# A change to a kernel

A Trainium2 kernel in raw Bass. Each change is traced through the code before it is run; then its result is given, and at the end why.

## The inputs

From the reference program:

~~~python
D_MODEL = 2048
BATCH = 1
SEQ = 256
DEPTH = 2
MEM_LEN = 256
HEAD_DIM = 128
RET_HEADS = 4
RET_WIDTH = RET_HEADS * HEAD_DIM
RET_CHUNK = 128
MLA_HEADS = 4
MLA_NOPE = 128
MLA_ROPE = 64
MLA_V = 128
MLA_Q_RANK = 384
MLA_KV_RANK = 128
MLA_WIDTH = MLA_HEADS * MLA_V
ATTN_BLOCK = 128
MLSTM_HEADS = 4
MLSTM_WIDTH = MLSTM_HEADS * HEAD_DIM
MLSTM_CHUNK = 128
CONV_WIDTH = 4
MEM_HEADS = 4
MEM_WIDTH = MEM_HEADS * HEAD_DIM
MIX_WIDTH = RET_WIDTH + MLA_WIDTH + MLSTM_WIDTH + MEM_WIDTH
ROPE_THETA = 10000.0
LN_EPS = 1e-5
RMS_EPS = 1e-6
DEEPNORM_ALPHA = (2 * DEPTH) ** 0.25
DEEPNORM_BETA = (8 * DEPTH) ** -0.25
IN_SPLITS = (RET_WIDTH, RET_WIDTH, RET_WIDTH,
             MLA_Q_RANK, MLA_KV_RANK, MLA_ROPE,
             MLSTM_WIDTH, MLSTM_WIDTH, MLSTM_WIDTH,
             MLSTM_HEADS, MLSTM_HEADS,
             MEM_WIDTH,
             MIX_WIDTH)
IN_WIDTH = sum(IN_SPLITS)
kernel_name = "hymba_ret_mla_mlstm_deepnorm"
_drawn_inputs = setup_inputs
def setup_inputs(seed: int = 0) -> dict:
    key = jax.random.key(seed)
    ks = jax.random.split(key, 24)
    f32 = jnp.float32
    def nrm(k, shape, std):
        return jax.random.normal(k, shape, f32) * std
    def gain(k, shape):
        return 1.0 + 0.02 * jax.random.normal(k, shape, f32)
    L = DEPTH
    return {
        "x": nrm(ks[0], (BATCH, SEQ, D_MODEL), 1.0),
        "mem": nrm(ks[1], (BATCH, MEM_LEN, D_MODEL), 1.0),
        "positions": jnp.tile(jnp.arange(SEQ, dtype=jnp.int32)[None, :], (BATCH, 1)),
        "w_in": nrm(ks[2], (L, D_MODEL, IN_WIDTH), D_MODEL ** -0.5),
        "ret_norm_g": gain(ks[3], (L, RET_WIDTH)),
        "mla_q_norm_g": gain(ks[4], (L, MLA_Q_RANK)),
        "mla_w_uq": nrm(ks[5], (L, MLA_Q_RANK, MLA_HEADS * (MLA_NOPE + MLA_ROPE)), MLA_Q_RANK ** -0.5),
        "mla_kv_norm_g": gain(ks[6], (L, MLA_KV_RANK)),
        "mla_w_ukv": nrm(ks[7], (L, MLA_KV_RANK, MLA_HEADS * (MLA_NOPE + MLA_V)), MLA_KV_RANK ** -0.5),
        "ml_conv_w": nrm(ks[8], (L, CONV_WIDTH, MLSTM_WIDTH), CONV_WIDTH ** -0.5),
        "ml_conv_b": nrm(ks[9], (L, MLSTM_WIDTH), 0.02),
        "ml_w_q": nrm(ks[10], (L, MLSTM_HEADS, HEAD_DIM, HEAD_DIM), HEAD_DIM ** -0.5),
        "ml_w_k": nrm(ks[11], (L, MLSTM_HEADS, HEAD_DIM, HEAD_DIM), HEAD_DIM ** -0.5),
        "ml_i_bias": nrm(ks[12], (L, MLSTM_HEADS), 0.1),
        "ml_f_bias": jnp.linspace(3.0, 6.0, MLSTM_HEADS, dtype=f32)[None, :] + nrm(ks[13], (L, MLSTM_HEADS), 0.1),
        "ml_skip": gain(ks[14], (L, MLSTM_WIDTH)),
        "ml_norm_g": gain(ks[15], (L, MLSTM_WIDTH)),
        "w_mem_kv": nrm(ks[16], (L, D_MODEL, 2 * MEM_WIDTH), D_MODEL ** -0.5),
        "w_out": nrm(ks[17], (L, MIX_WIDTH, D_MODEL), DEEPNORM_BETA * MIX_WIDTH ** -0.5),
        "ln_g": gain(ks[18], (L, D_MODEL)),
        "ln_b": nrm(ks[19], (L, D_MODEL), 0.02),
    }
def setup_inputs(seed=0):
    import zlib
    import numpy as np
    out = dict(_drawn_inputs(seed))
    spreads = {}
    factors = {'mem': 3.695,
     'ret_norm_g': 8.0,
     'mla_q_norm_g': 8.0,
     'mla_kv_norm_g': 8.0,
     'ml_conv_b': 8.0,
     'ml_i_bias': 64.0,
     'ml_skip': 23.343,
     'ml_norm_g': 8.0,
     'w_mem_kv': 3.553}
    for name, (base, spread) in spreads.items():
        noise = np.random.default_rng([zlib.crc32(name.encode()), seed]).standard_normal(out[name].shape)
        drawn = base * np.exp(spread * noise) if base else spread * noise
        out[name] = __import__('jax').numpy.asarray(drawn.astype(out[name].dtype))
    for name, factor in factors.items():
        out[name] = (out[name] * factor).astype(out[name].dtype)
    return out
~~~

## The kernel

This version passes the check below. Parts that the changes do not touch are left out, as marked.

~~~python
from contextlib import ExitStack
import numpy as np
import concourse.bass as bass
from concourse import mybir
F32 = mybir.dt.float32
F32R = mybir.dt.float32r
I32 = mybir.dt.int32
ALU = mybir.AluOpType
ACT = mybir.ActivationFunctionType
AX = mybir.AxisListType
P = 128
DEPTH = 2
D_MODEL = 2048
SEQ = 256
MEM_LEN = 256
HEADS = 4
HD = 128
NOPE, ROT = 128, 64
QRANK, KVRANK = 384, 128
TAPS = 4
NT = SEQ // P
# ... lines 22 to 36 left out
SMALL = AKV_W - KVRANK
C_GATE, C_CQ = ROT, ROT + 2 * HEADS
# ... lines 39 to 42 left out
CHUNKS = [("memv", W, "tok"), ("memk", W, "tok"), *_halves("lx", "cq"),
# ... lines 44 to 49 left out
CI = {c[0]: i for i, c in enumerate(CHUNKS)}
# ... lines 51 to 54 left out
SPAN = [KT // 2 if layout == "feat" else KT for _, _, layout in CHUNKS]
WIDTH = [2 * w if layout == "feat" else w for _, w, layout in CHUNKS]
# ... lines 57 to 68 left out
C_RETG, C_CG, C_CONVW, C_CONVB, C_SKIP, C_MLG, C_IB, C_FB = 0, 4, 8, 24, 28, 32, 36, 37
C_LNG, C_LNB = 38, 38 + KT
NCOLS = 38 + 2 * KT
# ... lines 72 to 78 left out
LATER_PE, LATER_ACT, LATER_DVE = {}, {}, {}
def _put(table, slot, *step):
    table.setdefault(slot, []).append(step)
for _j in range(8):
    _put(LATER_PE, 18 + _j // 2 * 4, "xT", _j)
for _h in range(HEADS):
    _put(PE_AT, (71, 75, 81, 87)[_h], "mem_scores", _h)
    _put(PE_AT, 156, "mla_scores", _h)
# ... lines 87 to 93 stand in the diff
        (138, "mla_qn", 0), (138, "mla_qn", 1), (142, "mla_v", 0), (142, "mla_v", 1),
        (190, "mla_out", 0), (190, "ret_scores", 0), (190, "ret_scores", 1),
        (200, "ret_out", 0), (200, "mla_out", 1), (200, "ret_scores", 2), (200, "ret_scores", 3),
        (208, "ret_out", 1)]:
    _put(PE_AT, _s, *_step)
NBANK = 4
ACT_AT = {}
for _j in range(8):
    _put(LATER_ACT, 8 + 3 * _j // 2, "normalise", _j)
    _put(LATER_ACT, 23 + _j // 2 * 4 + _j % 2, "x_hi", _j)
    _put(FIRST_ACT, 15 + 2 * _j, "x_hi", _j)
    if _j:
        _put(FIRST_ACT, 2 * _j - 1, "m_hi", _j + 1)
_put(FIRST_ACT, 0, "m_hi", 1)
_put(FIRST_ACT, 44, "rotary", 0)
for _h in range(HEADS):
    _put(ACT_AT, (78, 82, 88, 94)[_h], "mem_exp", _h)
    _put(ACT_AT, (102, 103, 110, 111)[_h], "mem_pT", _h)
    _put(ACT_AT, (163, 166, 175, 178)[_h], "mla_exp", _h)
for _s, *_step in [
# ... lines 114 to 117 left out
        (65, "silu_conv", 0), (66, "silu_conv", 1), (62, "cq", 0), (70, "cq", 1), (84, "akv", 0), (85, "akv", 1),
        (77, "ml_fold", 0), (95, "ml_q", 0), (96, "ml_q", 1),
# ... lines 120 to 123 left out
        (145, "mla_v", 0), (147, "mla_v", 1), (150, "qrT", 0), (151, "kpeT", 0),
# ... lines 125 to 129 left out
    _put(ACT_AT, _s, *_step)
DVE_AT = {}
for _j in range(8):
    _put(LATER_DVE, (24, 26, 28, 30, 32, 34, 37, 38)[_j], "x_lo", _j)
    _put(FIRST_DVE, 16 + 2 * _j, "x_lo", _j)
    _put(FIRST_DVE, 22 + 2 * _j, "angles", _j)
# ... lines 136 to 143 stand in the diff
    _put(DVE_AT, (81, 85, 93, 97)[_h], "turn_head", "mem", _h)
    _put(DVE_AT, (103, 104, 111, 112)[_h], "lo", "mem_pT", _h)
    _put(DVE_AT, (161, 164, 173, 176)[_h], "mla_max", _h)
    _put(DVE_AT, (165, 168, 177, 180)[_h], "mla_norm", _h)
    _put(DVE_AT, (166, 169, 178, 181)[_h], "turn_head", "mla", _h)
for _s, *_step in [
        (20, "memv", 0), (22, "memv", 1),
        (36, "turn", "memk"), (211, "turn", "z3"), (228, "turn", "z2"), (45, "joined", "lx", 0), (53, "joined", "lx", 1),
        (61, "joined", "cq", 0), (69, "joined", "cq", 1),
        (237, "joined", "z1_", 0), (245, "joined", "z1_", 1),
        (110, "mem_out", 0), (118, "mem_out", 1),
# ... lines 155 to 161 stand in the diff
        (127, "ml_out", 0), (128, "ml_out", 1), (132, "ml_out", 2), (134, "ml_out", 3),
        (136, "cell_gate", 0), (137, "cell_gate", 1), (139, "cell_stats", 0), (140, "cell_stats", 1),
        (142, "cell_norm", 0), (144, "cell_norm", 1), (145, "turn", "cell"),
        (137, "q_rope", 0), (138, "q_rope", 1), (139, "turn_rotary", 0),
        (162, "cellT", 0), (168, "cellT", 1),
        (148, "rope_rq", 0), (150, "rope_rq", 1), (152, "turn", "rq"),
        (170, "rope_rk", 0), (171, "rope_rk", 1), (174, "turn", "rk"),
        (194, "mla_out", 0), (204, "mla_out", 1),
        (193, "ret_weigh", 0), (195, "ret_weigh", 1), (203, "ret_weigh", 2), (205, "ret_weigh", 3),
        (206, "ret_stats", 0), (208, "ret_norm", 0), (212, "ret_stats", 1), (214, "ret_norm", 1), (215, "ret_gate", 0), (216, "turn", "ret"),
# ... lines 172 to 175 left out
    _put(DVE_AT, _s, *_step)
TURNS = ("c", "cell", "rq", "rk", "ret", "rot", "mla0", "mla1", "memk", "z3", "z2", "mem0", "mem1")
TURN_COLS = {n: 6 * P if n == "rot" or n[:3] == "mla" else 4 * SEQ for n in TURNS}
# ... lines 179 to 185 left out
for _n, _t in enumerate(KEPT_SLOTS):
    _put(LATER_ACT, _t, "kept_hi", _n)
    _put(LATER_DVE, _t + 1, "kept_lo", _n)
for _k in range(3):
    _put(ACT_AT, 45 + _k, "wuq", _k)
    _put(DVE_AT, 46 + _k, "lo", "wuq", _k)
_put(ACT_AT, 125, "cqT", 0)
_put(DVE_AT, 129, "lo", "cqT", 0)
# ... lines 194 to 221 left out
class Signal:
    def __init__(self, sem, per_layer, before=0, step=1):
        self.sem, self.per_layer, self.before, self.step = sem, per_layer, before, step
    def at(self, layer, i):
        return layer * (self.per_layer * self.step) + (self.before + i + 1) * self.step
def build_trunk(nc, a, out):
    ctx = ExitStack()
    with ctx:
        def sb(name, shape, dt=F32):
            return ctx.enter_context(nc.sbuf_tensor(name, shape, dt))
        def signal(name, per_layer, before=0, step=1):
            return Signal(ctx.enter_context(nc.semaphore(name)), per_layer, before, step)
# ... lines 234 to 257 left out
        cols, stats = sb("cols", [P, NCOLS]), sb("stats", [P, 8, 6])
# ... lines 259 to 261 left out
        qr = sb("qr", [P, NT, HEADS * ROT])
        qrT = sb("qrT", [P, 2, SEQ])
# ... lines 264 to 272 left out
        small = sb("small", [P, NT, SMALL])
# ... lines 274 to 299 left out
        row = [B[6][0:HEADS, r * SEQ:(r + 1) * SEQ] for r in range(4)]
# ... lines 301 to 303 left out
        cT = B[8][:, 0:1024].rearrange("p (j t) -> p j t", j=4)
# ... lines 305 to 341 left out
        early = [Br[i][:, :].rearrange("p (a k t) -> p a k t", a=2, k=2) for i in (1, 2, 3, 0)]
        def y_part(part, j):
# ... lines 344 to 349 stand in the diff
        tri, big = const[:, K_TRI:K_TRI + TRI], const[:, K_BIG:K_BIG + TRI]
        acc = ctx.enter_context(nc.psum_tensor("acc", [P, 2, 2, 512], F32))
        work = ctx.enter_context(nc.psum_tensor("work", [P, NBANK, 512], F32))
        raw_full = [signal(f"raw_full{s}", PAIRS // RAW, step=16) for s in range(RAW)]
# ... lines 354 to 360 left out
        job_done = signal("job_done", 0)
        bank_read = [signal(f"bank_read{b}", 0, before=1) for b in range(NBANK)]
        memb_in = [signal(f"mem_in{q}", 0, step=16) for q in range(len(MEM_PIECES))]
        rotary_in, ident_in, const_in = (signal(n, 0, step=16) for n in ("rotary_in", "ident_in", "const_in"))
        x_in = [signal(f"x_in{cb}", 0, step=16) for cb in range(4)]
        kept_in = [signal(f"kept_in{q}", 0, step=16) for q in range(4)]
        kept_hi, kept_lo, gb0_free = signal("kept_hi", 0), signal("kept_lo", 0), signal("gb0_free", 0)
        raw_head = signal("raw_head", 0, step=16)
        head_hi, head_lo = signal("head_hi", 0), signal("head_lo", 0)
        xT_in = [signal(f"xT_in{q}", 0, step=16) for q in range(4)]
# ... lines 371 to 373 left out
        cols_in = signal("cols_in", 1, step=16)
        lw_in = signal("lw_in", 1, step=16)
        mlaw_in = signal("mlaw_in", 2, step=16)
        gb0_in, gb_in = signal("gb0_in", 0, step=16), signal("gb_in", 0, step=16)
# ... lines 378 to 382 left out
        conv_done, xc_done = signal("conv_done", 1), signal("xc_done", 2)
        lx_pad = signal("lx_pad", 1)
# ... lines 385 to 391 stand in the diff
        gap_done, decay_done = signal("gap_done", 4), signal("decay_done", 4)
        max_done, exp_done, prob_done = signal("max_done", 8), signal("exp_done", 4), signal("prob_done", 8)
# ... lines 394 to 405 left out
        turn_out = {n: signal(f"turn_out_{n}", 1, step=16) for n in TURNS}
        turn_in = {n: signal(f"turn_in_{n}", 1, step=64) for n in TURNS}
# ... lines 408 to 414 left out
        stored = signal("stored", 0, step=16)
# ... lines 416 to 418 left out
        def stand_alone(eng):
            eng.sem_inc(alone.sem, 1)
# ... lines 421 to 431 left out
        def bank(l, job):
            return work[:, bank_of(l, job)[0], :]
        def wait_job(eng, l, *jobs):
            eng.wait_ge(job_done.sem, job_done.at(0, max(JOB[(l, *job)] for job in jobs)))
# ... lines 436 to 442 left out
        def free_bank(l, *job):
            return bank_read[bank_of(l, job)[0]].sem
# ... lines 445 to 451 left out
        def wait_acc_read(eng, l, c, halves=2):
            n, p = acc_turn(l, c)
            eng.wait_ge(acc_read[p].sem, acc_read[p].at(0, 2 * n + halves - 1))
        def acc_sem(l, name):
            return acc_read[acc_turn(l, CI[name])[1]].sem
# ... lines 457 to 473 left out
        def operand(l, name, i):
# ... lines 475 to 479 left out
            if name == "cqT":
                return cT[:, 0:3, :], uq_high(l)[1], uq_low[1], uq_split.sem
            if name == "ckvT":
                return cT[:, 3, :], ckvp[0], ckvp[1], kv_split.sem
# ... lines 484 to 505 left out
        def _(sp):
            for l in range(DEPTH):
                for m in range(PAIRS):
# ... lines 509 to 519 left out
                    if m == 4:
                        sp.dma_start(cols[:, :], a["cols"][l:l + 1, :].rearrange("o (p n) -> p (o n)", p=P))\
# ... lines 522 to 529 left out
                    if l == 0 and m == 14:
                        sp.dma_start(ident, a["ident"]).then_inc(ident_in.sem, 16)
# ... lines 532 to 548 left out
                    if l == 1 and m == 32:
                        wait_chunk(sp, l, CI["memk"])
                        sp.dma_start(gb0_place[:, :], a["gb"][0:1, :].partition_broadcast(P).rearrange("p o n -> p (o n)"))\
                          .then_inc(gb0_in.sem, 16)
# ... lines 553 to 560 stand in the diff
                    if m == 57:
                        sp.wait_ge(mrow_out.sem, mrow_out.at(l, 0))
                        wait_job(sp, l, ("ml_q", 1))
                        sp.dma_start(B[3][:, 0:1024], a["mrow"].rearrange("h t -> (h t)").partition_broadcast(P))\
                          .then_inc(mrow_in.sem, 16)
                    if m in TURN_OUT_AT:
                        name = TURN_OUT_AT[m]
                        sp.wait_ge(squared[name].sem, squared[name].at(l, squared[name].per_layer - 1))
                        sp.dma_start(a["turn"][TURNS.index(name), :, 0:TURN_COLS[name]], squares[name]).then_inc(turn_out[name].sem, 16)
                    if m in TURN_IN_AT:
# ... lines 571 to 581 left out
                        for b in range(4):
                            sp.dma_start(turn_to[name][b * 32:(b + 1) * 32, :].rearrange("c (a n) -> c a n", a=4),
                                         a["turn"][TURNS.index(name), :, b * n:(b + 1) * n]
# ... lines 585 to 613 left out
        def _(pool):
# ... lines 615 to 637 left out
        def _(act):
# ... lines 639 to 643 left out
            def link(ins):
                ins.then_inc(act_own.sem, 1)
                links[0] += 1
                act.wait_ge(act_own.sem, links[0])
# ... lines 648 to 653 left out
            for l in range(DEPTH):
# ... lines 655 to 700 left out
                def hi_of(name):
                    def go(i):
# ... lines 703 to 717 left out
                        src, part, _, _ = operand(l, name, i)
# ... lines 719 to 727 left out
                def mem_exp(h):
# ... lines 729 to 735 left out
                    e.then_inc(free_bank(l, "mem_scores", h), 1)
# ... lines 737 to 747 left out
                def akv(i):
                    wait_chunk(act, l, CI["akv"])
                    if i:
                        act.activation(small[:, i, :], A(l, "akv", i)[:, KVRANK:AKV_W], ACT.Copy)
                        act.activation(junk[:, 0:KVRANK], A(l, "akv", i)[:, 0:KVRANK], ACT.Square,
                                       accum_out=sumsq[:, 0, i:i + 1]).then_inc(sq_done.sem, 1)
# ... lines 754 to 757 left out
                def aq(i):
                    wait_chunk(act, l, CI["aq"])
# ... lines 760 to 763 left out
                    if i:
                        s.then_inc(sq_done.sem, 1)
                    else:
                        link(s)
                def pair(name, dst):
                    def evacuate(i):
                        wait_job(act, l, (name, i))
                        act.activation(dst[:, 2 * i:2 * i + 2, :], bank(l, (name, i)).rearrange("p (j t) -> p j t", j=2),
                                       ACT.Copy).then_inc(free_bank(l, name, i), 1)
                    return evacuate
                def ml_fold(_):
                    wait_job(act, l, ("ml_fold", 0))
                    act.wait_ge(conv_done.sem, conv_done.at(l, 0))
                    act.activation(qk[:, :, :], bank(l, ("ml_fold", 0)).rearrange("p (h d) -> p h d", h=HEADS), ACT.Copy)\
                       .then_inc(free_bank(l, "ml_fold", 0), 1)
                def softplus(_):
                    act.wait_ge(gate_abs.sem, gate_abs.at(l, 0))
                    link(act.activation(row[2], row[2], ACT.Exp, scale=-1.0))
                    act.activation(row[2], row[2], ACT.Ln, bias=1.0).then_inc(softplus_done.sem, 1)
                def gate_floor(_):
                    act.wait_ge(scan_done.sem, scan_done.at(l, 0))
                    act.activation(row[3], row[3], ACT.Exp, scale=-1.0).then_inc(floor_done.sem, 1)
# ... lines 786 to 788 left out
                def lv(i):
                    wait_chunk(act, l, CI["lv"])
# ... lines 791 to 793 left out
                def lo_(i):
                    wait_chunk(act, l, CI["lo"])
                    act.activation(sigo[:, i, :], A(l, "lo", i), ACT.Sigmoid).then_inc(acc_sem(l, "lo"), 1)
                def rv_(i):
                    wait_chunk(act, l, CI["rv"])
# ... lines 799 to 808 left out
                def mla_v(i):
                    wait_job(act, l, ("mla_v", 1))
                    act.activation(mlaV[:, i, :], bank(l, ("mla_v", i)), ACT.Copy).then_inc(free_bank(l, "mla_v", i), 1)
# ... lines 812 to 820 left out
                def silu(g, i):
                    if g == 0:
                        wait_chunk(act, l, CI["z0"])
# ... lines 824 to 831 left out
                    wait_joined(act, l, f"z{g}_", i)
                    act.activation(sums(f"z{g}_", i), sums(f"z{g}_", i), ACT.Silu).then_inc(silu_done.sem, 1)
# ... lines 834 to 869 left out
        def _(pe):
            pe.sem_inc(tile_used.sem, RING)
# ... lines 872 to 874 left out
            for l in range(DEPTH):
                def take(*job):
                    b, u = bank_of(l, job)
                    stand_alone(pe)
                    pe.wait_ge(bank_read[b].sem, bank_read[b].at(0, u - 1))
                    return work[:, b, :]
                def turn(dst, src):
                    return pe.transpose(dst, src, ident[0:src.shape[0], 0:src.shape[0]])
# ... lines 883 to 889 left out
                def xT(j):
                    pe.wait_ge(ident_in.sem, 16)
# ... lines 892 to 897 left out
                    m.then_inc(job_done.sem, 1)
                def mem_scores(h):
                    if h == 0:
                        pe.wait_ge(kq_split.sem, kq_split.at(l, 3))
                    o = take("mem_scores", h)
# ... lines 903 to 905 left out
                    m.then_inc(job_done.sem, 1)
                def mem_out(q):
                    wait_acc_read(pe, l, CI["memv"])
                    pe.wait_ge(pt_split.sem, pt_split.at(l, 2 * q + 1))
                    o = take("mem_out", q)
# ... lines 911 to 916 left out
                    m.then_inc(job_done.sem, 1)
                def ml_fold(_):
                    pe.wait_ge(lw_in.sem, lw_in.at(l, 0))
                    o = take("ml_fold", 0)
                    for h in range(HEADS):
                        m = pe.matmul(o[:, h * HD:(h + 1) * HD], lw[:, 0, h, :], lw[:, 1, h, :], start=True, stop=True)
                    m.then_inc(job_done.sem, 1)
                def ml_q(q):
                    if q == 0:
                        wait_read(pe, l, ("ml_fold", 0))
                    pe.wait_ge(xc_done.sem, xc_done.at(l, q))
                    o = take("ml_q", q)
                    for h in (2 * q, 2 * q + 1):
# ... lines 930 to 944 stand in the diff
                def ml_scores(h):
                    if h == 0:
                        wait_read(pe, l, ("ml_q", 0), ("ml_q", 1))
                    causal_scores(take("ml_scores", h), xcT, lqT, h).then_inc(job_done.sem, 1)
                def ml_out(h):
                    if h == 0:
                        wait_acc_read(pe, l, CI["lv"])
                    wait_read(pe, l, ("ml_scores", h))
                    o = take("ml_out", h)
# ... lines 954 to 956 left out
                    pe.matmul(o[:, e:2 * e], pt[:, 2 * P:3 * P], lv1[:, 1, h, :], start=False, stop=True)\
                      .then_inc(job_done.sem, 1)
                def mla_qr(i):
                    pe.wait_ge(uq_split.sem, uq_split.at(l, 3))
                    (wh, ch), (wl, cl) = uq_high(l), uq_low
                    o = take("mla_qr", i)
# ... lines 963 to 966 left out
                    m.then_inc(job_done.sem, 1)
                def mla_kn(q):
                    pe.wait_ge(kv_split.sem, kv_split.at(l, 2))
                    o = take("mla_kn", q)
                    for h in (2 * q, 2 * q + 1):
                        m = product(o[:, (h % 2) * 256:(h % 2 + 1) * 256], both(wukvp, lambda x: x[:, h, 0, :]), ckvp)
                    m.then_inc(job_done.sem, 1)
                def mla_qn(q):
# ... lines 975 to 980 left out
                    m.then_inc(job_done.sem, 1)
                def mla_v(i):
                    o = take("mla_v", i)
                    product(o.rearrange("p (h e) -> p h e", h=HEADS), both(ckvp, lambda x: x[:, i * P:(i + 1) * P]),
                            both(wukvp, lambda x: x[:, :, 1, :])).then_inc(job_done.sem, 1)
                def mla_scores(h):
# ... lines 987 to 992 left out
                    for i, (c0, c1) in enumerate(((0, P), (P, TRI))):
                        q = slice(i * P, (i + 1) * P)
                        pe.matmul(o[:, c0:c1], qnT[:, h, q], knT[:, h, 0:c1 - c0], start=True, stop=False)
                        m = pe.matmul(o[:, c0:c1], qrT[:, h // 2, q], krT[:, h % 2, 0:c1 - c0], start=False, stop=True)
                    m.then_inc(job_done.sem, 1)
                def mla_out(q):
# ... lines 999 to 1001 left out
                    o = take("mla_out", q)
# ... lines 1003 to 1008 left out
                    m.then_inc(job_done.sem, 1)
                def ret_scores(h):
# ... lines 1011 to 1014 left out
                    o, q, k = take("ret_scores", h), turned_block("rq", h), rkT[:, h, :]
                    pe.matmul(o[:, 0:256].rearrange("p (i a r) -> p i a r", i=NT, a=4), k[:, 0:P], q, start=True, stop=True)
                    pe.matmul(o[:, 256:TRI].rearrange("p (a r) -> p a r", a=4), k[:, P:2 * P], q[:, 1], start=True, stop=True)\
                      .then_inc(job_done.sem, 1)
                def ret_out(q):
                    wait_acc_read(pe, l, CI["rv"])
                    wait_read(pe, l, ("ret_scores", 2 * q), ("ret_scores", 2 * q + 1))
                    o = take("ret_out", q)
                    for h in (2 * q, 2 * q + 1):
                        pt, c, v = probT[:, h % 2, :], (h % 2) * 256, slice(h * HD, (h + 1) * HD)
                        pe.matmul(o[:, c:c + P], pt[:, 0:P], rv[:, 0, v], start=True, stop=True)
                        pe.matmul(o[:, c + P:c + 256], pt[:, P:2 * P], rv[:, 0, v], start=True, stop=False)
# ... lines 1027 to 1033 stand in the diff
                         "ret_scores": ret_scores, "ret_out": ret_out}
                for t in range(SLOTS):
                    c, k = PLACE[t]
# ... lines 1037 to 1047 left out
                    if l == 0 and name == "memv" and k and k in [first for first, _ in MEM_PARTS]:
                        pe.wait_ge(mem_lo.sem, [first for first, _ in MEM_PARTS].index(k) + 1)
# ... lines 1050 to 1138 left out
        def _(dve):
# ... lines 1140 to 1143 left out
            for p in range(2):
                dve.sem_inc(acc_read[p].sem, 2)
            for b in range(NBANK):
                dve.sem_inc(bank_read[b].sem, 1)
            dve.sem_inc(lo_done.sem, 2 * RAW)
            links = [0]
            def link(ins):
                ins.then_inc(dve_own.sem, 1)
                links[0] += 1
                dve.wait_ge(dve_own.sem, links[0])
# ... lines 1154 to 1178 left out
            for l in range(DEPTH):
# ... lines 1180 to 1198 left out
                def x_lo_(j):
                    dve.wait_ge(x_hi.sem, x_hi.at(l, j))
                    src, part = xT0[:, j, :].rearrange("p (k t) -> p k t", k=2), xh[:, 2 * j:2 * j + 2, :].bitcast(F32)
                    if l:
# ... lines 1203 to 1208 left out
                        m.then_inc(free_bank(l, "xT", j), 1)
# ... lines 1210 to 1214 left out
                def gain(b):
# ... lines 1216 to 1221 left out
                def offset(b):
# ... lines 1223 to 1225 left out
                    if b == 7:
                        dve.sem_inc(gb0_free.sem, 1)
# ... lines 1228 to 1246 left out
                def memv(i):
                    wait_chunk(dve, l, CI["memv"])
# ... lines 1249 to 1255 left out
                def turn_head(name, h):
                    dve.wait_ge(prob_done.sem, prob_done.at(l, h + (HEADS if name == "mla" else 0)))
                    if (name, h) == ("mem", 0):
                        wait_job(dve, l, ("ml_fold", 0))
# ... lines 1260 to 1283 left out
                def out_pair(name, dst):
                    def evacuate(q):
# ... lines 1286 to 1288 left out
                        dve.tensor_copy(dst[:, 2 * q:2 * q + 2, :], bank(l, (name, q)).rearrange("p (j t) -> p j t", j=2))\
                           .then_inc(free_bank(l, name, q), 1)
# ... lines 1291 to 1310 left out
                def turn_rotary(_):
# ... lines 1312 to 1316 left out
                def rms_(r):
                    dve.wait_ge(sq_done.sem, sq_done.at(l, r))
                    if r:
                        link(dve.tensor_tensor(sumsq[:, 1, :], sumsq[:, 1, :], sumsq[:, 2, :], ALU.add))
                    dve.tensor_scalar(sumsq[:, r, :], sumsq[:, r, :], 1.0 / (KVRANK, QRANK)[r], RMS_EPS,
                                      ALU.mult, ALU.add).then_inc(var_done.sem, 1)
                def ckv(_):
                    dve.wait_ge(rms_done.sem, rms_done.at(l, 0))
                    for i in range(NT):
                        dve.tensor_scalar(cqn[:, i, QRANK:QRANK + KVRANK], A(l, "akv", i)[:, 0:KVRANK], rms[:, 0, i:i + 1],
                                          None, ALU.mult).then_inc(acc_sem(l, "akv"), 1)
                def cqn_(i):
# ... lines 1329 to 1332 left out
                    if i:
                        wait_acc_read(dve, l, CI["aq"])
                        wait_acc_read(dve, l, CI["akv"])
                def turn(name):
                    if name == "cell":
                        dve.wait_ge(cell_done.sem, cell_done.at(l, 0))
                    if name == "rq":
                        wait_job(dve, l, ("mla_v", 1))
                    if name == "ret":
                        dve.wait_ge(ret_gated.sem, ret_gated.at(l, 0))
                    if name in READ_FROM_ACC:
                        wait_chunk(dve, l, CI[name])
                    if name in ("z3", "z2"):
                        last = {"z3": "rk", "z2": "mla1"}[name]
                        dve.wait_ge(turn_out[last].sem, turn_out[last].at(l, 0))
                    src = acc[:, acc_turn(l, CI[name])[1], :, :].rearrange("p i n -> p (i n)") if name in READ_FROM_ACC \
                        else turn_from[name]
                    dve.transpose(squares[name].rearrange("p (b k r) -> p k b r", b=4, r=32),
                                  src.rearrange("p (k b c) -> p k b c", b=4, c=32)).then_inc(squared[name].sem, 1)
                    if name in READ_FROM_ACC:
                        dve.wait_ge(squared[name].sem, squared[name].at(l, 0))
                        dve.sem_inc(acc_sem(l, name), 2)
                def kpe_rope(_):
                    dve.wait_ge(tables.sem, 1)
                    for i in range(NT):
                        src = small[:, i, 0:ROT].rearrange("p (a f) -> p a f", a=2)
# ... lines 1359 to 1362 left out
                    for i in range(NT):
                        t1, t2 = tmp[:, i * P:i * P + ROT], tmp[:, i * P + ROT:i * P + P]
                        m = dve.tensor_tensor(krr[:, i, :].rearrange("p (d e) -> p d e", d=2),
                                              t1.unsqueeze(1).to_broadcast([P, 2, ROT]),
# ... lines 1367 to 1379 stand in the diff
                        link(dve.tensor_scalar(row[1], row[1], 0.0, None, ALU.min))
                        dve.wait_ge(softplus_done.sem, softplus_done.at(l, 0))
                        link(dve.tensor_tensor_scan(row[3], row[1], row[2], 0.0, ALU.add, ALU.subtract))
                    elif part == 1:
                        link(dve.tensor_tensor(row[0], row[0], row[3], ALU.subtract))
                    else:
                        link(dve.tensor_tensor_scan(row[1], row[0], row[0], 0.0, ALU.max, ALU.max))
                        dve.tensor_tensor(row[3], row[3], row[1], ALU.add).then_inc(scan_done.sem, 1)
                def skip(_):
                    wait_job(dve, l, ("ml_scores", HEADS - 1))
                    for j in range(4):
                        m = dve.tensor_scalar(mls[:, j, :], xcT[:, j, :], cols[:, C_SKIP + j:C_SKIP + j + 1], None, ALU.mult)
                    m.then_inc(skip_done.sem, 1)
                def ones(_):
# ... lines 1394 to 1396 left out
                def cT_(i):
                    wait_turned(dve, l, "c")
                    t = turn_to["c"].rearrange("p (a i j r) -> p i j a r", a=4, i=NT, j=4)[:, i]
# ... lines 1400 to 1405 stand in the diff
                    for g in range(2):
                        m = dve.transpose(gate_squares[:, 8 * g:8 * g + 8, :], rows[:, 3 * g])
                    m.then_inc(gates_squared.sem, 1)
                def ml_gap(h):
# ... lines 1410 to 1416 stand in the diff
                    dve.scalar_tensor_tensor(gap[:, h % 2, 0:256], o, gcol[:, 0, h:h + 1], big[:, 0:256],
                                             ALU.subtract, ALU.max)
                    dve.scalar_tensor_tensor(gap[:, h % 2, 256:TRI], o[:, P:256], gcol[:, 1, h:h + 1], big[:, 256:TRI],
                                             ALU.subtract, ALU.max).then_inc(gap_done.sem, 1)
                def ml_weigh(h):
                    wait_job(dve, l, ("ml_scores", h), ("ml_out", h - 2) if h >= 2 else ("mem_out", 1))
                    dve.wait_ge(decay_done.sem, decay_done.at(l, h))
                    dve.scalar_tensor_tensor(probT[:, h % 2, 0:TRI], bank(l, ("ml_scores", h))[:, 0:TRI], HEAD_SCALE,
                                             gap[:, h % 2, :], ALU.mult, ALU.mult).then_inc(free_bank(l, "ml_scores", h), 1)
                def ml_out(h):
                    wait_job(dve, l, ("ml_out", h), ("ml_scores", HEADS - 1))
                    o = bank(l, ("ml_out", h))[:, 0:NT * (HD + 1)].rearrange("p (i e) -> p i e", i=NT)
# ... lines 1429 to 1435 left out
                    m.then_inc(free_bank(l, "ml_out", h), 1)
                def cell_gate(i):
                    wait_acc_read(dve, l, CI["lo"])
                    wait_read(dve, l, ("ml_out", HEADS - 1))
                    link(dve.tensor_tensor(cell[:, i, :], cell[:, i, :], sigo[:, i, :], ALU.mult))
                def cell_stats(i):
# ... lines 1442 to 1448 left out
                    if i:
                        dve.tensor_scalar(stats[:, :, 0], mv[:, :, 1], LN_EPS, None, ALU.add).then_inc(cell_var.sem, 1)
# ... lines 1451 to 1473 left out
                def q_rope(i):
                    wait_job(dve, l, ("mla_qr", i))
                    link(rope(qr[:, i, :], bank(l, ("mla_qr", i))[:, 0:HEADS * ROT], cos[:, i, FR:], sin[:, :, i, FR:], FM))
                    dve.sem_inc(free_bank(l, "mla_qr", i), 1)
                    dve.tensor_tensor(qr[:, i, :], qr[:, i, :], tmp[:, 0:HEADS * ROT], ALU.add).then_inc(qr_done.sem, 1)
                    dve.wait_ge(qr_done.sem, qr_done.at(l, i))
                def rope_ret(name, dst, n):
                    def go(i):
                        wait_chunk(dve, l, CI[name])
# ... lines 1483 to 1485 left out
                        wait_acc_read(dve, l, CI[name], halves=i + 1)
                        dve.tensor_tensor(dst[:, i, :], dst[:, i, :], tmp[:, :], ALU.add).then_inc(roped.sem, 1)
                        dve.wait_ge(roped.sem, roped.at(l, n + i))
                    return go
                def mla_max(h):
                    wait_job(dve, l, ("mla_scores", h))
                    dve.tensor_tensor(prob[:, h % 2, 0:TRI], bank(l, ("mla_scores", h))[:, 0:TRI], tri, ALU.add)\
                       .then_inc(free_bank(l, "mla_scores", h), 1)
# ... lines 1494 to 1505 left out
                def ret_weigh(h):
                    wait_job(dve, l, ("ret_scores", h), *([("ret_out", 0)] if h >= 2 else []))
                    dve.tensor_tensor(probT[:, h % 2, 0:TRI], bank(l, ("ret_scores", h))[:, 0:TRI], decay[:, h, :],
                                      ALU.mult).then_inc(free_bank(l, "ret_scores", h), 1)
                def ret_block(q, n):
                    return bank(l, ("ret_out", q))[:, n * HD:(n + 1) * HD]
                def ret_stats(q):
# ... lines 1513 to 1520 left out
                    dve.tensor_scalar(stats[:, 0:4, 0], mv[:, 0:4, 1], LN_EPS, None, ALU.add).then_inc(ret_var.sem, 1)
                def ret_norm(q):
# ... lines 1523 to 1527 left out
                    m.then_inc(free_bank(l, "ret_out", q), 1)
                    if q:
                        wait_read(dve, l, ("ret_out", q))
                        dve.sem_inc(ret_normed.sem, 1)
                def ret_gate(_):
                    dve.wait_ge(ret_normed.sem, ret_normed.at(l, 0))
                    wait_acc_read(dve, l, CI["z0"])
                    dve.tensor_tensor(retn, retn, gate0, ALU.mult).then_inc(ret_gated.sem, 1)
                def joined_(name, q):
                    p = acc_turn(l, CI[f"{name}{q}"])[1]
                    dve.wait_ge(lo_part.sem, lo_part.at(l, JOINED.index((name, q))))
                    dve.tensor_tensor(sums(name, q), acc[:, p, :, 0:SEQ], sums(name, q), ALU.add).then_inc(joined.sem, 1)
                    wait_joined(dve, l, name, q)
                    dve.sem_inc(acc_read[p].sem, 2)
# ... lines 1542 to 1550 left out
                def residual(c, *only):
# ... lines 1552 to 1555 left out
                    for i in only or range(NT):
                        xc = X[:, i, OUTCOL[c]:OUTCOL[c] + w]
                        dve.scalar_tensor_tensor(xc, xc, ALPHA, A(l, name, i)[:, 0:w], ALU.mult, ALU.add)\
                           .then_inc(acc_sem(l, name), 1)
                    for i in only or range(NT):
                        wait_acc_read(dve, l, OUT0 + c, halves=i + 1)
                        m = dve.bn_stats(ln_stats[:, i, c, :], X[:, i, OUTCOL[c]:OUTCOL[c] + w])
                    return m
# ... lines 1564 to 1570 stand in the diff
                         "ret_weigh": ret_weigh, "ret_stats": ret_stats, "ret_norm": ret_norm,
                         "gate": gate, "ret_gate": ret_gate, "residual": residual, "joined": joined_}
                for t in range(AHEAD, SLOTS + AHEAD):
# ... lines 1574 to 1584 left out
                dve.tensor_scalar(ln_stats[:, :, 0, 0], ln_mv[:, :, 1], LN_EPS, None, ALU.add).then_inc(ln_var.sem, 1)
# ... lines 1586 to 1588 left out
            for i in range(NT):
# ... lines 1590 to 1594 left out
                link(dve.scalar_tensor_tensor(xc, xc, ALPHA, A(l, CHUNKS[LAST][0], i)[:, 0:D_MODEL - OUTCOL[c]],
                                              ALU.mult, ALU.add))
# ... lines 1597 to 1599 left out
                dve.tensor_scalar(ln_stats[:, i, 0, 0:1], ln_mv[:, i, 1:2], LN_EPS, None, ALU.add).then_inc(ln_var.sem, 1)
# ... lines 1601 to 1656 left out
def kernel(**inputs):
# ... lines 1658 to 1695 left out
    for name, v in arrays.items():
        v = np.ascontiguousarray(v)
        maps[f"in_{name}"] = v
        args[name] = nc.dram_tensor(f"in_{name}", v.shape, mybir.dt.from_np(v.dtype), kind="ExternalInput").ap()
    args["turn"] = nc.dram_tensor("turn", (len(TURNS), P, 4 * SEQ), F32, kind="Internal").ap()
    args["mrow"] = nc.dram_tensor("mrow", (HEADS, SEQ), F32, kind="Internal").ap()
# ... lines 1702 to 1705 left out
~~~

## The check

Each version is built for the chip and then run in the instruction-level simulator with its race detector on. The run must end, and the outputs must be finite and agree with the reference within bounds. A version can fail by a data race, a semaphore race, a deadlock, NaN or inf, wrong values, a read of memory that it has not written, or a refusal by the build. The simulator fills memory that was never written with NaN and refuses most reads of bytes that still belong to an earlier tile. The race detector takes semaphore waits and drains, with what follows from them, as order. Queue order serves between TensorE's matmuls and transposes, except in the row-tile case below; on another engine it does not order a compute instruction's write after an earlier compute instruction's read, whatever the distance. It also counts as data races, when nothing orders them, two engines on one PSUM bank and 32-partition quadrant, reads included; two matmuls from different row tiles of one tiling mode into one bank and quadrant; and two Pool instructions in which different Q7 cores both read or both write the same 16 partitions, the cores being counted from each operand's start partition. A wait on an engine's compute instruction covers its earlier compute instructions. Most reads of SBUF or PSUM bytes last written under another tensor's name are refused, padding included.

## Change 1, to the kernel above

~~~diff
--- before.py
+++ after.py
@@ -87,7 +87,6 @@
 for _s, *_step in [
         (106, "mem_out", 0), (113, "mem_out", 1),
         (72, "ml_fold", 0), (91, "ml_q", 0), (91, "ml_q", 1),
-        (91, "gateT", 0),
         (112, "ml_scores", 0), (112, "ml_scores", 1), (121, "ml_scores", 2), (121, "ml_scores", 3),
         (121, "ml_out", 0), (121, "ml_out", 1), (129, "ml_out", 2), (129, "ml_out", 3),
         (132, "mla_qr", 0), (132, "mla_qr", 1), (135, "mla_kn", 0), (135, "mla_kn", 1),
@@ -136,8 +135,8 @@
     if _j > 2:
         _put(FIRST_DVE, 2 * _j - 1, "m_lo", _j + 1)
     _put(DVE_AT, (49, 50, 51, 52, 55, 57, 59, 60)[_j], "conv", _j)
-    _put(LATER_DVE, 248 + _j, "gain", _j)
-    _put(LATER_DVE, 256 + 2 * _j, "offset", _j)
+    _put(LATER_DVE, (185, 185, 189, 189, 189, 193, 193, 196)[_j], "gain", _j)
+    _put(LATER_DVE, (199, 200, 201, 203, 203, 203, 203, 222)[_j], "offset", _j)
 for _h in range(HEADS):
     _put(DVE_AT, (76, 80, 86, 92)[_h], "mem_max", _h)
     _put(DVE_AT, (80, 84, 90, 96)[_h], "mem_norm", _h)
@@ -155,7 +154,7 @@
         (123, "lo", "wukv", 0), (125, "lo", "wukv", 1), (128, "lo", "ckvT", 0),
         (54, "lo", "memk", 0), (56, "lo", "memk", 1), (63, "lo", "cq", 0), (71, "lo", "cq", 1),
         (86, "rms", 0), (88, "ckv", 0), (89, "kpe_rope", 0),
-        (95, "gates", 0), (99, "gate_scan", 0), (100, "gate_scan", 1), (101, "gate_scan", 2), (113, "ones", 0), (105, "gate_squares", 0),
+        (87, "gate_turn", 0), (95, "gates", 0), (99, "gate_scan", 0), (100, "gate_scan", 1), (101, "gate_scan", 2), (113, "ones", 0), (105, "gate_squares", 0),
         (102, "rms", 1), (107, "cqn", 0), (108, "cqn", 1), (109, "turn", "c"), (120, "cT", 0), (122, "cT", 1),
         (112, "ml_gap", 0), (113, "ml_gap", 1), (119, "ml_gap", 2), (120, "ml_gap", 3),
         (117, "ml_weigh", 0), (118, "ml_weigh", 1), (124, "ml_weigh", 2), (126, "ml_weigh", 3), (126, "skip", 0),
@@ -344,6 +343,8 @@
             if j < len(early):
                 return early[j][:, part, :, :]
             return (xh, xl)[part][:, OUT_ORDER[2 * j]:OUT_ORDER[2 * j] + 2, :]
+        col_squares = qrT[:, :, :].rearrange("p a (g n) -> p (a g) n", n=32)[:, 0:2 * NT]
+        gate_rows = qr[0:HEADS, :, :].rearrange("p g (i n) -> p (g i) n", i=NT)
         gate_squares = tmp[0:32, :].rearrange("p (n r) -> p n r", r=32)
         ident = ident_buf[:, :]
         decay = const[:, K_DECAY:K_DECAY + HEADS * TRI].rearrange("p (h c) -> p h c", h=HEADS)
@@ -385,7 +386,7 @@
         sq_done, var_done, rms_done = signal("sq_done", 2), signal("var_done", 2), signal("rms_done", 2)
         kpe_done = signal("kpe_done", 1)
         gate_abs, softplus_done = signal("gate_abs", 1), signal("softplus_done", 1)
-        gates_squared, gates_in = signal("gates_squared", 1), signal("gates_in", 1, step=64)
+        gates_squared, gates_in = signal("gates_squared", 2), signal("gates_in", 2, step=64)
         mrow_out, mrow_in = signal("mrow_out", 1, step=16), signal("mrow_in", 1, step=16)
         scan_done, floor_done = signal("scan_done", 1), signal("floor_done", 1)
         skip_done, ones_done = signal("skip_done", 1), signal("ones_done", 1)
@@ -553,8 +554,13 @@
                     if m == 55:
                         sp.wait_ge(scan_done.sem, scan_done.at(l, 0))
                         sp.dma_start(a["mrow"], row[1]).then_inc(mrow_out.sem, 16)
+                    if m == 48:
+                        sp.wait_ge(gates_squared.sem, gates_squared.at(l, 0))
+                        for b in range(4):
+                            sp.dma_start(gate_rows[:, :, b * 32:(b + 1) * 32],
+                                         col_squares[b * 32:b * 32 + HEADS, :, :]).then_inc(gates_in.sem, 16)
                     if m == 56:
-                        sp.wait_ge(gates_squared.sem, gates_squared.at(l, 0))
+                        sp.wait_ge(gates_squared.sem, gates_squared.at(l, 1))
                         for b in range(4):
                             sp.dma_start(gcol[b * 32:(b + 1) * 32, :, :],
                                          gate_squares[:, b::4, 0:HEADS]).then_inc(gates_in.sem, 16)
@@ -930,15 +936,6 @@
                         m = pe.matmul(o[:, (h % 2) * 256:(h % 2 + 1) * 256], qk[:, h, :], xcT[:, h, :],
                                       start=True, stop=True)
                     m.then_inc(job_done.sem, 1)
-                def gateT(_):
-                    pe.wait_ge(ident_in.sem, 16)
-                    wait_acc_read(pe, l, CI["akv"])
-                    o = take("gateT", 0)
-                    for g in range(2):
-                        for i in range(NT):
-                            m = turn(o[0:HEADS, g * 256 + i * P:g * 256 + (i + 1) * P],
-                                     small[:, i, C_GATE + g * HEADS:C_GATE + (g + 1) * HEADS])
-                    m.then_inc(job_done.sem, 1)
                 def causal_scores(o, kT_, qT_, h):
                     pe.matmul(o[:, 0:256], kT_[:, h, 0:P], qT_[:, h, :], start=True, stop=True)
                     return pe.matmul(o[:, 256:TRI], kT_[:, h, P:2 * P], qT_[:, h, P:2 * P], start=True, stop=True)
@@ -1027,7 +1024,7 @@
                         m = pe.matmul(o[:, c + P:c + 256], pt[:, 2 * P:3 * P], rv[:, 1, v], start=False, stop=True)
                     m.then_inc(job_done.sem, 1)
                 steps = {"xT": xT, "mem_scores": mem_scores, "mem_out": mem_out,
-                         "ml_fold": ml_fold, "ml_q": ml_q, "gateT": gateT,
+                         "ml_fold": ml_fold, "ml_q": ml_q,
                          "ml_scores": ml_scores, "ml_out": ml_out, "mla_qr": mla_qr, "mla_kn": mla_kn,
                          "mla_qn": mla_qn, "mla_v": mla_v,
                          "mla_scores": mla_scores, "mla_out": mla_out,
@@ -1367,13 +1364,12 @@
                                               t2.unsqueeze(1).to_broadcast([P, 2, ROT]), ALU.add)
                     m.then_inc(kpe_done.sem, 1)
                 def gates(_):
-                    wait_job(dve, l, ("gateT", 0), ("ml_fold", 0))
+                    wait_job(dve, l, ("ml_fold", 0))
+                    dve.wait_ge(gates_in.sem, gates_in.at(l, 0))
                     dve.wait_ge(turn_out["mem0"].sem, turn_out["mem0"].at(l, 0))
                     dve.wait_ge(cols_in.sem, cols_in.at(l, 0))
-                    o = bank(l, ("gateT", 0))
-                    dve.tensor_scalar(row[0], o[0:HEADS, 0:SEQ], cols[0:HEADS, C_IB:C_IB + 1], None, ALU.add)
-                    link(dve.tensor_scalar(row[1], o[0:HEADS, SEQ:2 * SEQ], cols[0:HEADS, C_FB:C_FB + 1], None, ALU.add))
-                    dve.sem_inc(free_bank(l, "gateT", 0), 1)
+                    dve.tensor_scalar(row[0], qr[0:HEADS, 0, :], cols[0:HEADS, C_IB:C_IB + 1], None, ALU.add)
+                    link(dve.tensor_scalar(row[1], qr[0:HEADS, 1, :], cols[0:HEADS, C_FB:C_FB + 1], None, ALU.add))
                     dve.scalar_tensor_tensor(row[2], row[1], -1.0, row[1], ALU.mult, ALU.max).then_inc(gate_abs.sem, 1)
                 def gate_scan(part):
                     if part == 0:
@@ -1400,6 +1396,13 @@
                     dve.tensor_tensor(cT[:, :, i * P:(i + 1) * P].rearrange("p j (a r) -> p j a r", a=4), t,
                                       cols[:, C_CG:C_CG + 4].unsqueeze(2).unsqueeze(3).to_broadcast([P, 4, 4, 32]), ALU.mult)\
                        .then_inc(c_scaled.sem, 1)
+                def gate_turn(_):
+                    dve.wait_ge(sq_done.sem, sq_done.at(l, 0))
+                    for g in range(2):
+                        c = C_GATE + g * HEADS
+                        for i in range(NT):
+                            m = dve.transpose(col_squares[:, g * NT + i, :], small[:, i, c:c + 32])
+                    m.then_inc(gates_squared.sem, 1)
                 def gate_squares_(_):
                     dve.wait_ge(floor_done.sem, floor_done.at(l, 0))
                     rows = B[6][0:32, 0:4 * SEQ].rearrange("p (r n c) -> p r n c", r=4, c=32)
@@ -1410,7 +1413,7 @@
                     dve.wait_ge(mrow_in.sem, mrow_in.at(l, 0))
                     dve.wait_ge(const_in.sem, 16)
                     if h == 0:
-                        dve.wait_ge(gates_in.sem, gates_in.at(l, 0))
+                        dve.wait_ge(gates_in.sem, gates_in.at(l, 1))
                     if h >= 2:
                         wait_read(dve, l, ("ml_scores", h - 2))
                     o = mrow[:, h, :]
@@ -1564,7 +1567,7 @@
                 steps = {"angles": angles_, "lo": lo_of, "x_lo": x_lo_, "m_lo": m_lo, "gain": gain, "offset": offset, "kept_lo": kept_lo_, "y_lo": y_lo_, "memv": memv, "mem_max": mem_max, "mem_norm": mem_norm,
                          "mem_out": out_pair("mem_out", memo), "conv": conv, "rms": rms_, "ckv": ckv, "cqn": cqn_,
                          "kpe_rope": kpe_rope, "gates": gates, "gate_scan": gate_scan, "skip": skip, "ones": ones,
-                         "turn": turn, "turn_head": turn_head, "turn_rotary": turn_rotary, "cT": cT_, "gate_squares": gate_squares_, "ml_gap": ml_gap, "ml_weigh": ml_weigh, "ml_out": ml_out,
+                         "turn": turn, "turn_head": turn_head, "turn_rotary": turn_rotary, "cT": cT_, "gate_turn": gate_turn, "gate_squares": gate_squares_, "ml_gap": ml_gap, "ml_weigh": ml_weigh, "ml_out": ml_out,
                          "cell_gate": cell_gate, "cell_stats": cell_stats, "cell_norm": cell_norm, "cellT": cellT,
                          "q_rope": q_rope, "rope_rq": rope_ret("rq", rqt, 0), "rope_rk": rope_ret("rk", rkt, 2),
                          "mla_max": mla_max, "mla_norm": mla_norm, "mla_out": out_pair("mla_out", mlao),
~~~

### Trace

1. The diff, hunk by hunk.
   - PE_AT loses `(91, "gateT", 0)`, one use of a `work` bank.
   - LATER_DVE moves `gain` to slots 185–196 and `offset` to 199–222 (before: 248–255 and 256–270).
   - DVE_AT gains `(87, "gate_turn", 0)`.
   - New views: `col_squares` over `qrT`, `gate_rows` over `qr[0:HEADS]`.
   - `gates_squared` and `gates_in` go to two per layer.
   - SP gains four DMAs at m == 48; at m == 56 the wait moves to index 1.
   - PE function `gateT` and its table entry go.
   - DVE `gates` reads `qr` instead of the bank.
   - DVE `gate_turn` is added; `ml_gap` waits for `gates_in` index 1; the table gains `gate_turn`.

2. Shapes. `qrT` is [128, 2, 256], so `(a g) n` with n=32 gives 16 blocks, of which 0:4 are taken: the first 128 columns. `small[:, i, c:c+32]` with C_GATE = 64, HEADS = 4 gives c = 64 or 68, ending at 96 or 100. SMALL = AKV_W - KVRANK, and C_CQ = ROT + 8 = 72. Is SMALL at least 100? The akv chunk holds kv rank, rope, 8 gates and, by the name C_CQ, part of the query rank. `cqn` needs QRANK = 384 columns from `aq` and from `small` at C_CQ onward. The defining lines are left out. If aq had the full 512-wide bank, no cq part would be needed in `small`. A C_CQ constant shows that some part lies there. SMALL is 256 - 128 = 128, which exceeds 100, so the read stays in the row and in written columns.

3. Transposes. The source is [128, 32] and the output [128, 32]: VectorE transposes 32×32 blocks. Output partition b*32+r, column n holds source partition b*32+n, column r. So heads 0–3 sit at partitions b*32 to b*32+3, column = token in the block. `col_squares[:, g*NT+i, :]` covers blocks 0,1 for g=0 and 2,3 for g=1. The DMA source is [4, 4, 32], the destination `gate_rows[:, :, b*32:(b+1)*32]`.

4. `gate_rows`: `qr` is [128, NT=2, 256], viewed `p g (i n)` with i=2, n=128, giving [4, 4, 128] indexed g*2+i. Token = i*128 + b*32 + n, so row g holds 256 tokens in order. `qr[0:HEADS, 0, :]` is the input gate, `qr[.., 1, :]` the forget gate, matching the old columns 0:SEQ and SEQ:2*SEQ. Each DMA's partition is dim 0 on both sides. The values agree.

5. Who writes `small` before `gate_turn`? `akv(i)` on ScalarE writes `small[:, i, :]`, and at i=1 the Square follows with `sq_done` +1. `gate_turn` waits for `sq_done.at(l, 0)` = 2l+1. The i=0 branch is partly left out, but the i=1 increment comes from a later ScalarE instruction, and a wait on it covers the earlier ones. Does another increment meet count 2l+1 first? `aq` increments once, at i=1, after akv in the ACT list; it is the second. `sq_done` has two per layer, consistent. `rms` 0 at slot 86 already waits for the same value.

6. Semaphores. `gates_squared`: `gate_turn` then `gate_squares` each add 1 per layer: values 2l+1 and 2l+2. Both are on DVE, slots 87 and 105, in order. SP waits for 2l+1 at m=48, for 2l+2 at m=56. `gates_in`: step 64, two per layer; first batch 128l+64, second 128l+128. Could the second batch's increments meet the wait for 128l+64? The second batch is issued after `gates_squared` 2l+2, hence after `gate_squares`, which waits `floor_done`, after `gates` has waited. So the first batch is whole by then. Increments of four DMAs to a semaphore with one full count are as before. Closed.

7. Does SP at m=48 block something `gates` needs, or form a cycle? The SP order has if m==55, then m==48, then 56; m values differ. `gate_turn` needs `sq_done`, from akv at ACT slot 85, needing the akv chunk on PE. The weights for it must be loaded before m=48 is passed. PE slot 84 or so uses raw data whose pair index is below about 48, if a pair feeds several slots. The m=55 entry already waits for `scan_done` from slot 101, and m=57 for `ml_q`. Scan at slot 101 pairs with m=55, so a wait for slot 87 at m=48 is in proportion: 14 slots earlier against 7 pairs earlier, and the turn at slot 80s sits with its own SP entries. A hang would need the work up to `gate_turn` to require pair 49 or later; PLACE is left out. With PAIRS unseen, m=55 for slot 101 gives lead in pairs; at two slots a pair, m=48 is slot 96, and akv ends by slot 84. No cycle shows.

8. Reuse of `qrT` and `qr`. Within the layer, `qrT` is next written by ACT `qrT` at slot 150, which needs `turn_rotary`, slot 139, behind `q_rope`. Its order after the DMA's read: `gates` on DVE waits for `gates_in`, and later DVE work signals ACT. `qr` is written by `q_rope` at slot 137 on the same DVE, after `gates` reads qr; queue order does not order a write after a read on DVE. But `gates` ends in `link` and `gate_abs`; the first tensor_scalar is an earlier DVE instruction than the linked one, which is waited on, so both reads are complete. Closed.

9. The other direction, layer 1. `gate_turn` on DVE writes `qrT` columns 0:128 of a=0, read in layer 0 by PE `mla_scores`. DVE's `mla_max` waits for `mla_scores` h=3 in layer 0. Closed. The DMA into `qr` in layer 1 must follow layer 0's last reader of `qr`: `turn_rotary` on DVE, and its `squared` increment. SP waits for `squared["rot"]` at its turn-out in layer 0, and for `gates_squared` 3, from a later DVE instruction. A wait covers earlier DVE ones. Closed. In layer 0 do other users of `qr` or `qrT` exist, such as aliases? Left out.

10. Removed waits. `gateT` on PE waited for `ident_in` and for akv's acc reads. PE transposes later are only `xT`, which waits for `ident_in` itself. Was the akv wait protecting something? Its acc half is reused under acc_read elsewhere. JOB counts come from the PE_AT table, so they shrink alike; `gates`' bank increment went too. `gates` keeps the `ml_fold` wait, which guards `row` in B[6].

11. Moved `gain` and `offset`. LATER_DVE acts with layer 1 tables. `gb0` is loaded by SP at l=1, m=32 into `gb0_place` after the memk chunk; `gain` presumably reads it and multiplies X. Previously `gain` was at 248, before `residual`. Moving earlier: `offset(7)` releases `gb0_free`, now at slot 222 against 270. Does X at slots 185–203 still serve another reader? `gain` b touches X from layer 0's normalised rows; LATER_ACT `normalise` runs at 8–18 and xT at 18–30, `x_hi`/`x_lo` to slot 38. All readers of normalised X are done by slot 38, and X's next use is `residual` in the output chunks. The first output residual must come after its columns' `offset`: `offset` 7 at 222 precedes the `turn z2` at 228 and z1's joins, so output chunks come after. Gain b precedes offset b: 196 before 199. DVE `gain` then `offset` on the same bytes needs a wait; the distance shrinks to gain 7 at 196 and offset 0 at 199, but offset 7 at 222. Bodies are left out.

12. `gain` early: does `gb0_place` share a buffer with something live at 185–222? The load is at m=32 of layer 1, so it is live from then until `gb0_free`; earlier release only shortens. Order of slot lists: offset slots 199..203, 222 ascend. Closed as far as printed.

13. Hang class of VectorE: `gates` reads `qr` and `cols`, both at partition 0, same quadrant. `gate_turn` is single input. Writes at partition 0 onward. The DMA sources start at b*32 with 4 partitions, legal; the four disjoint column ranges do not overlap.

14. Weighing. The riskiest new access is the SP write into `qr` in layer 1 after the rotary reads, closed by `gates_squared.at(1, 0)` coming from a later DVE instruction. What remains open is SP position m=48 against PE progress and the hidden bodies of `gain`/`offset`. No printed line fails, so a pass is forecast.

Verdict before the run: it passes the check (chance of passing: 75 in 100).

### Result

The version passed the check.

## Why change 1 passed

A near version deadlocked:

~~~text
DeadlockException: Deadlock detected!
simulate(): machine quiescent with 50 timeline(s) still parked — deadlock:
  core 0 I-1289: parked on SemWait { wait: SyncWait { sync_type: semaphore, id: 106, ant_name: Some("tile_used"), wait_mode: sem_ge_imm, wait_value: Some(94), wait_reg: None }, receive_overhead_ns: 8 }
  core 0 I-172: parked on SemWait { wait: SyncWait { sync_type: semaphore, id: 105, ant_name: Some("lo_done"), wait_mode: sem_ge_imm, wait_value: Some(98), wait_reg: None }, receive_overhead_ns: 0 }
[cut]
~~~

From that version to this one:

~~~diff
--- before.py
+++ after.py
@@ -1398,5 +1398,5 @@
                        .then_inc(c_scaled.sem, 1)
                 def gate_turn(_):
-                    wait_acc_read(dve, l, CI["akv"])
+                    dve.wait_ge(sq_done.sem, sq_done.at(l, 0))
                     for g in range(2):
                         c = C_GATE + g * HEADS
~~~

The place most easily broken is the first wait of `gate_turn`. It must come after ScalarE has filled `small`, and it must not depend on anything DVE issues later. `dve.wait_ge(sq_done.sem, sq_done.at(l, 0))` does both. In `akv`, the `sq_done` increment rides on the Square that follows the copy into `small[:, i, :]` at i=1. By the check's rule, a wait on an engine's compute instruction covers its earlier compute instructions. `rms` 0 at slot 86 already needs the same value, so the wait adds no new dependency.

The near version had `wait_acc_read(dve, l, CI["akv"])` there. With its default `halves=2` that needs both reads of akv. `ckv` supplies `.then_inc(acc_sem(l, "akv"), 1)` for both halves, on DVE itself at slot 88, one slot after `gate_turn` at 87. DVE therefore waits for its own later instructions. The rule comes from the code: an increment issued behind a wait on the same queue cannot satisfy that wait.

The printed part of the message names only waits on `tile_used` (94) and `lo_done` (98). These are likely engines stalled behind DVE; the `acc_read` wait itself is not in the printed part. The old `gateT` could use that wait because it ran on PE.

On a chip. No chip run of this version is shown, and a pass in the simulator leaves that open.

The trace in hindsight. The forecast was right. Step 5 decided it: `sq_done` comes from ScalarE and covers the writes of `small`. It did not set slot 87 against `ckv` at 88, the order that excludes `acc_read` as the wait, and step 14 named another access as riskiest.

Step 11 is false: "the distance shrinks to gain 7 at 196 and offset 0 at 199". That distance was 255 to 256, one slot, and is now three. Per b, six distances grow; only b=5 (13 to 10) and b=6 (14 to 10) shrink.

Steps 2, 7, 10 and 11 rested on left-out lines or guesses, as did step 5's place of `aq` in the ACT list. The pass settles, in the simulator, the doubts about m == 48 and the moved `gain` and `offset`.

To carry over. When a step is moved to another engine, check for each wait it carries which engine makes the increments: if that is now the step's own queue, the increments must be issued before the wait.
